# A change to a kernel

A Trainium2 kernel in raw Bass. Each change is traced through the code before it is run; then its result is given, and at the end why.

## The inputs

From the reference program:

~~~python
D_MODEL = 1024
BATCH = 1
SEQ = 256
DEPTH = 1
GRID_W = 64
CTX_LEN = 256
FNET_DIM = 512
FNET_GROUPS = 4
FNET_GROUP_DIM = FNET_DIM // FNET_GROUPS
HG_DIM = 512
HG_HEADS = 4
HG_HEAD_DIM = HG_DIM // HG_HEADS
HG_CHUNK = 16
D_FF = 2816
CONV_K = 3
N_MOD = 6
EPS = 1e-6
OFF_FNET = 0
OFF_Q = OFF_FNET + FNET_DIM
OFF_FF = OFF_Q + HG_DIM
OFF_FB = OFF_FF + HG_DIM
OFF_I = OFF_FB + HG_DIM
OFF_G = OFF_I + HG_DIM
OFF_GA = OFF_G + HG_DIM
OFF_GB = OFF_GA + D_MODEL
IN_DIM = OFF_GB + D_MODEL
N_MEM = 256
MIX_WIDTH = D_MODEL
POOL_WIDTH = MIX_WIDTH // 2
POOL_GROUPS = 4
POOL_GROUP_DIM = POOL_WIDTH // POOL_GROUPS
POOL_WINDOWS = (2, 4, 8, 16)
GLA_VALUE_WIDTH = MIX_WIDTH - POOL_WIDTH
GLA_KEY_WIDTH = GLA_VALUE_WIDTH // 2
GLA_HEADS = 4
GLA_DK = GLA_KEY_WIDTH // GLA_HEADS
GLA_DV = GLA_VALUE_WIDTH // GLA_HEADS
GLA_GATE_RANK = 16
GLA_GATE_NORMALIZER = 16.0
GLA_CHUNK = 64
OFF_Q_2 = POOL_WIDTH
OFF_K = OFF_Q_2 + GLA_KEY_WIDTH
OFF_V = OFF_K + GLA_KEY_WIDTH
def setup_inputs(seed=0):
    out = dict(first_inputs(seed))
    for name, value in second_inputs(seed + 1).items():
        if name != "x":
            out[name + "_2"] = value
    return out
def setup_inputs(seed=0):
    import zlib
    import numpy as np
    out = dict(_drawn_inputs(seed))
    spreads = {}
    factors = {'ctx': 3.802,
     'c_ctx': 3.253,
     'hg_lb': 8.0,
     'hg_onorm_g': 3.762,
     'ffn_conv_b': 7.614,
     'gk_b_2': 3.334,
     'gla_norm_w_2': 2.92,
     'norm_xattn_w_2': 8.0,
     'norm_mem_w_2': 6.968,
     'ffn_conv_b_2': 45.449,
     'norm_ffn_w_2': 8.0}
    for name, (base, spread) in spreads.items():
        noise = np.random.default_rng([zlib.crc32(name.encode()), seed]).standard_normal(out[name].shape)
        drawn = base * np.exp(spread * noise) if base else spread * noise
        out[name] = jnp.asarray(drawn.astype(out[name].dtype))
    for name, factor in factors.items():
        out[name] = (out[name] * factor).astype(out[name].dtype)
    return out
~~~

## The kernel

This version passes the check below. Parts that the changes do not touch are left out, as marked.

~~~python
import itertools
import numpy as np
import concourse.bass as bass
from concourse import mybir
from contextlib import ExitStack
F32 = mybir.dt.float32
F32R = mybir.dt.float32r
U8 = mybir.dt.uint8
ALU = mybir.AluOpType
ACT = mybir.ActivationFunctionType
AX = mybir.AxisListType.X
KT = 8
L = 256
# ... lines 14 to 30 left out
IN_Q, IN_FF, IN_G, IN_GA = 4, 8, 20, 24
# ... lines 32 to 44 left out
AHEAD = ("down", "w_out2", "wo")
# ... lines 46 to 65 left out
    def ffn(up, down, beside=()):
# ... lines 67 to 82 left out
    for kind, n in FILL:
# ... lines 84 to 118 left out
NCH = len(CHUNKS)
INDEX = {(name, n, k0): j for j, (name, n, k0, _) in enumerate(CHUNKS)}
def ch(name, n, k0=0):
    return INDEX[name, n, k0]
LAST_IN = ("w_in", IN_GA + 15)
def low_by():
    out = []
    for j, (name, n, _, _) in enumerate(CHUNKS):
        if name == "up" and n in (0, 1, NFF):
            out.append("dve")
        elif (name == "up2" and n in (0, 1, NFF)) or (name, n) == ("down2", NFF - 2):
            out.append("dve")
        elif name in ("up", "down", "up2", "down2") or (name == "wk" and n in (4, 5)) or (name == "wv" and n < 2):
            out.append("pool")
        elif (name, n) == ("w_in2", 16):
            out.append("pool")
        elif j <= ch("w_in", IN_Q + 3):
            out.append("dve")
        elif j <= ch(*LAST_IN):
            out.append("dve")
        elif name in ("w_a", "w_b") or (name == "w_out" and n == 0):
# ... lines 140 to 149 left out
    def up(self, event):
        assert self.order[self.n] == event, (event, self.order[self.n])
        self.n += 1
        return self.sem
# ... lines 154 to 156 left out
    def up(self):
        self.n += 1
        return self.sem
# ... lines 160 to 162 left out
    def wait_ge(self, signal, event):
        if signal is None:
            return
        value = event if isinstance(signal, Steps) else signal.at[event]
        if self.passed.get(id(signal), 0) < value:
            self.e.wait_ge(signal.sem, value)
            self.passed[id(signal)] = value
class Ring:
    def __init__(self, n):
        self.until, self.n, self.slot = [(None, None)] * n, 0, {}
    def take(self, key, signal, event):
        assert key not in self.slot, key
        i = self.n % len(self.until)
        self.n += 1
        free, self.until[i] = self.until[i], (signal, event)
        self.slot[key] = i
        return i, free
# ... lines 180 to 182 left out
def program(nc, D):
    with ExitStack() as ctx:
        M = {}
        def put(name, kb, shape, dt=F32):
            M[name] = nc.alloc_sbuf_tensor_at(name, shape, dt, offset=MEM0 + int(kb * 1024))
# ... lines 188 to 216 left out
        put("sq", 84, [128, 2, 512])
        put("ht", 88, [128, 2, 512])
        Z = 94
        put("maskf", Z + 100, [128, 1280])
        put("ada_sc", Z + 44, [128, 8, 8, 256])
        put("arow", Z + 108, [128, 2, 256])
        put("cs", Z + 110, [128, 8, 32])
        put("hr", Z + 32, [128, 2, 512])
# ... lines 225 to 230 stand in the diff
        put("kk", Z + 48, [128, 2, 2, 4, L])
        put("near", 88, [128, 4, L])
        put("T", Z + 56, [128, 2048])
        put("mh", Z + 48, [128, 8, L], F32R)
        put("ml", Z + 56, [128, 8, L], F32R)
        put("Q2", Z + 64, [128, 2, 4, L])
        put("qx", Z + 72, [128, 4, L])
        put("V", Z + 76, [128, 4, 512])
        put("gab", Z + 84, [128, 16, L])
# ... lines 240 to 244 left out
        put("Gs", Z + 100, [128, 4, L])
# ... lines 246 to 294 left out
        banks = [psum[:, i, :] for i in range(8)]
        def signal(name, events=(0,), step=1):
            return Signal(ctx.enter_context(nc.semaphore(f"s_{name}")), events, step)
        def landed(name, events=(0,)):
            return signal(f"l_{name}", events, 16)
        class S:
# ... lines 301 to 310 left out
            chunk = signal("chunk", range(NCH))
# ... lines 312 to 327 left out
            hi = signal("hi", range(NCH))
# ... lines 329 to 335 left out
            hch = signal("hch", range(KT))
# ... lines 337 to 343 left out
            gab = signal("gab", range(16))
            sqo = signal("sqo", ("h0", "h1", "g0", "g1"))
            fm = signal("fm", [("PP", g) for g in range(4)] + [("hi", g) for g in range(4)])
            ybh = signal("ybh", range(2))
            memx = signal("memx", [(v, k) for k in MEM_ORDER for v in ("sq", "scaled", "hi")])
# ... lines 349 to 356 left out
            xh = signal("xh", [(name, j) for name in AHEAD for j in range(8)])
# ... lines 358 to 378 left out
            hcl = signal("hcl", range(KT))
# ... lines 380 to 383 left out
            pick = signal("pick", SCAN)
            upd = signal("upd", range(7))
            Qf = signal("Qf")
            Gs = signal("Gs", range(4))
            on = signal("on", [(f, h) for f in range(2) for h in range(4)])
            yb = signal("yb", [(0, n) for n in range(2)] + [(1, h) for h in range(4)])
            fml = signal("fml", range(4))
# ... lines 391 to 396 stand in the diff
            sums = signal("sums", [(name, j) for name in RESIDUALS for j in range(1, 8)])
            hn = signal("hn", range(8))
            h2l = signal("h2l", range(8))
            taps = signal("taps", FTILES)
            glu = signal("glu", FPAIRS)
            gl = signal("gl", FPAIRS)
# ... lines 403 to 431 left out
        lin_ring, aux_ring = Ring(4), Ring(4)
        def col(name, i=0, n=1):
            return vec[:, VOFF[name] + i:VOFF[name] + i + n]
        def lin_bank(key):
            return banks[lin_ring.slot[key]]
# ... lines 437 to 441 left out
        def lo(j):
            return (S.lo_dve if LOW_BY[j] == "dve" else S.lo_pool), j
# ... lines 444 to 468 left out
        def up_bank(f, i):
            return banks[gate_bank[i]] if f else lin_bank((f, i))
# ... lines 471 to 482 left out
        def last_chunk(kind, n):
            if kind == "fnet":
                return ch("w_in_t", 2 * n + 1)
            return ch("w_in", (IN_G if kind == "g" else IN_GA) + n)
# ... lines 487 to 533 left out
        def pe(e):
            w = Engine(e)
            def weights(c):
                return tuple(x[:, c % HL, :].rearrange("p (k n) -> p k n", k=8) for x in (whi, wlo))
            def lin(name, n, ps, x, free=(None, None), beside=None, late=False):
                c = ch(name, n)
                wh, wl = weights(c)
                xh, xl, high, high_event, low, low_event = x
                w.wait_ge(*free)
                w.wait_ge(S.hi, c)
                for k in range(KTILES[name]):
                    w.wait_ge(high, high_event(k))
                    e.matmul(ps, wh[:, k, :], xh(k), start=k == 0, stop=False)
                    if not late:
                        w.wait_ge(*lo(c))
                        e.matmul(ps, wl[:, k, :], xh(k), start=False, stop=False)
                    w.wait_ge(low, low_event(k))
                    t = e.matmul(ps, wh[:, k, :], xl(k), start=False, stop=k == KTILES[name] - 1 and not late)
                    if beside and k == 2:
                        beside()
                if late:
                    w.wait_ge(*lo(c))
                    for k in range(KTILES[name]):
                        t = e.matmul(ps, wl[:, k, :], xh(k), start=False, stop=k == KTILES[name] - 1)
                t.then_inc(S.chunk.up(c))
            def lins(columns, x, lag):
                xh, xl, high, high_event, low, low_event = x
                cs = [ch(name, n) for name, n, _, _ in columns]
                for c, (_, _, _, free) in zip(cs, columns):
                    w.wait_ge(*free)
                    w.wait_ge(S.hi, c)
                for k in range(KT + lag):
# ... lines 566 to 572 left out
                    if k >= lag:
                        for c, (_, _, ps, _) in zip(cs, columns):
                            w.wait_ge(*lo(c))
                            t = e.matmul(ps, weights(c)[1][:, k - lag, :], xh(k - lag), start=False,
                                         stop=k - lag == KT - 1)
                            if k - lag == KT - 1:
                                t.then_inc(S.chunk.up(c))
            def lin_parts(columns, x, cut, between=None, one_bank=False):
                xh, xl, high, high_event, low, low_event = x
                for part in (range(cut), range(cut, KT)):
                    for name, n, ps, free in columns:
                        c = ch(name, n)
                        wh, wl = weights(c)
                        w.wait_ge(*free)
                        w.wait_ge(S.hi, c)
# ... lines 588 to 593 left out
                        w.wait_ge(*lo(c))
                        for k in part:
                            t = e.matmul(ps, wl[:, k, :], xh(k), start=False, stop=k == KT - 1, skip_group_check=one_bank)
                        if part[-1] == KT - 1:
                            t.then_inc(S.chunk.up(c))
                        elif between and name == columns[0][0] and n == columns[0][1]:
                            between()
            def lin_tok(name, n, outs, x, frees):
                xh, xl, high, high_event, low, low_event = x
                for half in range(2):
                    c = ch(name, 2 * n + half)
                    wh, wl = (v[:, c % HL, :].rearrange("p (k n) -> p k n", n=256) for v in (whi, wlo))
                    w.wait_ge(S.hi, c)
                    for m in range(2 * len(outs)):
# ... lines 608 to 611 left out
                        for k4 in range(4):
                            k = 4 * half + k4
                            w.wait_ge(high, high_event(k))
                            e.matmul(ps, xh(k)[:, sl], wh[:, k4, :], start=k == 0 and m % 2 == 0, stop=False,
                                     skip_group_check=True)
                            w.wait_ge(low, low_event(k))
                            e.matmul(ps, xl(k)[:, sl], wh[:, k4, :], start=False, stop=False, skip_group_check=True)
                        w.wait_ge(*lo(c))
                        for k4 in range(4):
                            k = 4 * half + k4
                            t = e.matmul(ps, xh(k)[:, sl], wl[:, k4, :], start=False, stop=k == KT - 1,
                                         skip_group_check=True)
                    t.then_inc(S.chunk.up(c))
            def lin_rows(name, chunks, last, outs, x, frees, ready):
                xh, xl, high, high_event, low, low_event = x
                for n in chunks:
                    c = ch(name, n)
                    wh, wl = (v[:, c % HL, :].rearrange("p (k n) -> p k n", n=512) for v in (whi, wlo))
                    w.wait_ge(S.hi, c)
                    for m, ps in enumerate(outs):
# ... lines 632 to 640 left out
                        w.wait_ge(*lo(c))
# ... lines 642 to 646 left out
                    t.then_inc(S.chunk.up(c))
# ... lines 648 to 664 left out
            hc_x = (lambda k: M["hch"][:, k, 0:L], lambda k: M["hcl"][:, k, 0:L],
                    S.hch, lambda k: k, S.hcl, lambda k: k)
            mn = (lambda k: M["mnh"][:, k, :], lambda k: M["mnl"][:, k, :],
                  S.memx, lambda k: ("hi", k), S.mnl, lambda k: k)
            def of(hi, lo, high, high_event, low, low_event):
                return (lambda k: M[hi][:, k, :], lambda k: M[lo][:, k, :], high, high_event, low, low_event)
            def ahead(name):
                return of("h2h", "h2l", S.xh, lambda k: (name, k), S.xl, lambda k: (name, k))
# ... lines 673 to 680 left out
            for half in range(2):
                t = e.matmul(banks[2 + half], one_row, M["crow"][:, half * 512:half * 512 + 512], start=True, stop=True)
                lin_ring.until[2 + half] = (S.rowc, "cb")
# ... lines 684 to 702 left out
            for j in range(TOGETHER):
                slot, free = lin_ring.take(("ff", j), S.sgf, j)
                columns.append((ch("w_in", IN_FF + j), banks[slot][:, :], free))
            xh, xl, high, high_event, low, low_event = hc_all
            def step(k, which, between=None, lag=2):
                for c, ps, free in (columns[j] for j in which):
                    if k == 0:
                        w.wait_ge(*free)
                        w.wait_ge(S.hi, c)
                    w.wait_ge(high, high_event(k))
                    e.matmul(ps, weights(c)[0][:, k, :], xh(k), start=k == 0, stop=False)
                if between:
                    between()
                for c, ps, _ in (columns[j] for j in which):
                    if k >= lag:
                        w.wait_ge(*lo(c))
                        e.matmul(ps, weights(c)[1][:, k - lag, :], xh(k - lag), start=False, stop=False)
                for c, ps, _ in (columns[j] for j in which):
                    w.wait_ge(low, low_event(k))
                    e.matmul(ps, weights(c)[0][:, k, :], xl(k), start=False, stop=False)
                if k == KT - 1:
                    for c, ps, _ in (columns[j] for j in which):
                        for k in range(KT - lag, KT):
                            t = e.matmul(ps, weights(c)[1][:, k, :], xh(k), start=False, stop=k == KT - 1)
                        t.then_inc(S.chunk.up(c))
# ... lines 728 to 731 left out
            for i in range(2):
                w.wait_ge(S.ssx, f"half{i}")
                for m in range(4):
                    t = e.matmul(banks[6][:, m:m + 1], M["sqs"][:, 4 * i, m * 128:m * 128 + 128], ones[:, 0:1],
                                 start=i == 0 and m == 0, stop=i == 1, skip_group_check=True)
# ... lines 737 to 769 left out
            for i in range(4):
                aux_ring.until[i] = (S.hcl, KT - 1)
            for j in range(TOGETHER, 8):
                slot, free = lin_ring.take(("ff", j), S.sgf, j)
                lin("w_in", IN_FF + j, banks[slot][:, :], hc_all, free, late=j < TOGETHER + 2)
            slots = [lin_ring.take(("V", m), S.V, m) for m in range(4)]
            lin_rows("w_in_t", range(4, 8), 7, [banks[s] for s, _ in slots], hc_all, [f for _, f in slots],
                     [("V", m) for m in range(3)])
            for h in range(4):
                slot, free = lin_ring.take(("q", h), S.qx, h)
                lin("w_in", IN_Q + h, banks[slot][:, 0:L], hc_x, free)
            fnet = []
            def filler(kind, n):
                if kind == "fnet":
                    if n == 0:
# ... lines 785 to 793 stand in the diff
                    slot, free = aux_ring.take(("kcT", d, s), S.kcT, 2 * d + s)
                    w.wait_ge(*free)
                    for h in range(4):
                        t = e.transpose(banks[4 + slot][:, h * 128:h * 128 + 128],
                                        M["kk"][:, 1, d, h, s * 128:s * 128 + 128], ident[:, :])
                    t.then_inc(S.keyT.up(2 * d + s))
            for kind, n in BESIDE[0]:
                filler(kind, n)
# ... lines 802 to 833 left out
            for v in range(7):
# ... lines 835 to 846 left out
                for i, (kind, n) in enumerate(BESIDE[v + 1]):
                    if v == 6 and i == 2:
                        halves()
                    filler(kind, n)
# ... lines 851 to 870 left out
            for g in range(4):
                slot, free = lin_ring.take(("tok", g), S.fm, ("PP", g))
# ... lines 873 to 879 left out
            for g in range(4):
                slot, free = lin_ring.take(("dim", g), S.fml, g)
# ... lines 882 to 887 left out
            fm = of("fmh", "fml", S.fm, lambda k: ("hi", k), S.fml, lambda k: k)
            yb = of("ybh", "ybl", S.ybh, lambda k: k // 2, S.ybl, lambda k: k // 2)
            merged = of("mh", "ml", S.mh, lambda k: k, S.ml, lambda k: k)
            for j in range(8):
                slot, free = lin_ring.take(("w_a", j), S.ga, j)
                lin("w_a", j, banks[slot][:, 0:L], fm, free)
                slot, free = lin_ring.take(("w_b", j), S.ml, j)
                lin("w_b", j, banks[slot][:, 0:L], yb, free)
            def residual(name, x, turns=0, cut=KT - 1, between=None):
                columns = []
                for j in range(turns):
                    slot, free = lin_ring.take((name, j), S.xnew, (name, j))
# ... lines 900 to 902 left out
                for j in range(turns, 8):
                    slot, free = lin_ring.take((name, j), S.xnew, (name, j))
                    lin(name, j, banks[slot][:, 0:L], x, free, late=j < 3)
            def mem_key(j, beside=None):
                slot, free = lin_ring.take(("wk", j), S.kT, j)
                lin("wk", j, banks[slot][:, 0:L], mn, free, beside)
# ... lines 909 to 926 left out
            def lin_wide(name, n, ps, free, beside=None):
                c = ch(name, n)
                wh, wl = weights(c)
                w.wait_ge(*free)
                w.wait_ge(S.hi, c)
                for k in range(KT):
                    w.wait_ge(S.xh, ("wo", k))
# ... lines 934 to 938 left out
                w.wait_ge(*lo(c))
                for k in range(KT):
                    t = e.matmul(ps[:, 0:L], wl[:, k, :], M["h2"][:, k, 0, :], start=False, stop=k == KT - 1,
                                 skip_group_check=True)
                t.then_inc(S.chunk.up(c))
# ... lines 944 to 957 left out
            def slab(f, down, k):
                c = ch(down, k)
                wh, wl = weights(c)
                gh, gl = M["gh"][:, k % GRING, :], M["gl"][:, k % GRING, :]
                w.wait_ge(S.hi, c)
                w.wait_ge(S.gh, (f, k))
                for j in range(8):
# ... lines 965 to 969 left out
                    w.wait_ge(*lo(c))
# ... lines 971 to 975 left out
                t.then_inc(S.chunk.up(c))
            def slabs(f, down, ks):
                for k in ks:
                    w.wait_ge(S.hi, ch(down, k))
                    w.wait_ge(S.gh, (f, k))
                for j in range(8):
                    ps = down_at(f, j)
                    for k in ks:
                        c = ch(down, k)
                        wh, wl = weights(c)
                        gh, gl = M["gh"][:, k % GRING, :], M["gl"][:, k % GRING, :]
                        e.matmul(ps, wh[:, j, :], gh, start=False, stop=False, skip_group_check=True)
                        w.wait_ge(*lo(c))
# ... lines 989 to 991 left out
                        if j == 7:
                            t.then_inc(S.chunk.up(c))
# ... lines 994 to 997 left out
            def slab_rows(ks):
                for k in ks:
                    w.wait_ge(S.hi, ch("down2", k))
                    w.wait_ge(S.gh, (1, k))
                for b in range(4):
# ... lines 1003 to 1011 left out
                    for k in ks:
                        c = ch("down2", k)
                        wh, wl = whi[:, c % HL, cols], wlo[:, c % HL, cols]
# ... lines 1015 to 1018 left out
                        w.wait_ge(*lo(c))
                        t = e.matmul(y_at(b), gh, wl, start=False, stop=k == NFF - 1, skip_group_check=True)
                        if b == 3:
                            t.then_inc(S.chunk.up(c))
# ... lines 1023 to 1170 left out
        def act(e):
            w = Engine(e)
            at = [0]
            def splits(upto):
                for j in range(at[0], min(upto, NCH)):
                    name, n, k0, k1 = CHUNKS[j]
                    w.wait_ge(S.w[j % RAW], j)
                    if j >= HL:
                        w.wait_ge(S.chunk, j - HL)
                    e.activation(whi[:, j % HL, 0:(k1 - k0) * 128], raw[:, j % RAW, 0:(k1 - k0) * 128],
                                 ACT.Copy).then_inc(S.hi.up(j))
# ... lines 1182 to 1184 left out
            def by_row(key, out, bank):
                w.wait_ge(S.spread, key)
                e.activation(out, bank, ACT.Copy).then_inc(S.by_row.up(key))
# ... lines 1188 to 1199 left out
            def mem_step(k):
# ... lines 1201 to 1210 left out
                e.activation(ht, memT[:, k, :], ACT.Copy,
                             scale=col("norm_mem_w_2", k)).then_inc(S.memx.up(("scaled", k)))
                w.wait_ge(S.memx, ("scaled", k))
                e.activation(M["mnh"][:, k, :], ht, ACT.Copy).then_inc(S.memx.up(("hi", k)))
            def mem_key(j):
                splits(ch("wk", j) + HL)
                w.wait_ge(S.chunk, ch("wk", j))
                w.wait_ge(S.ada, 47)
                e.activation(M["kT"][:, j, :], lin_bank(("wk", j))[:, 0:L], ACT.Copy).then_inc(S.kT.up(j))
            def mem_value(n):
                splits(ch("wv", 2 * n) + HL)
                splits(ch("wv", 2 * n + 1) + HL)
                w.wait_ge(S.chunk, ch("wv", 2 * n + 1))
                w.wait_ge(S.inv, "mem")
                for m in range(2):
                    e.activation(M["vM"][:, m, n * 256:n * 256 + 256], lin_bank(("wv", n))[:, m * 256:m * 256 + 256],
                                 ACT.Copy, scale=rc("mem")[:, m:m + 1]).then_inc(S.vM.up((n, m)))
# ... lines 1228 to 1248 left out
            e.activation(M["cb"][:, :], c_rows, ACT.Copy).then_inc(S.rowc.up("cb"))
# ... lines 1250 to 1252 left out
            def row(k):
# ... lines 1254 to 1256 left out
                e.activation(M["arow"][:, k % 2, :], mod_row(k), ACT.Copy).then_inc(S.arow.up(k))
            def operand(k):
                w.wait_ge(S.modk, k)
                w.wait_ge(S.xr, k)
                if k > 1:
                    w.wait_ge(S.hcl, k - 2)
# ... lines 1263 to 1266 left out
                e.activation(M["hch"][:, k, :], ht_bank(k), ACT.Copy).then_inc(S.hch.up(k))
# ... lines 1268 to 1279 left out
            for j in range(8):
                c = ch("w_in", IN_FF + j)
                splits(c + HL)
                w.wait_ge(S.chunk, c)
                w.wait_ge(*sq_free["ff", j])
                e.activation(sq_at(("ff", j)), lin_bank(("ff", j))[:, :], ACT.Sigmoid).then_inc(S.sgf.up(j))
# ... lines 1286 to 1288 left out
            for m in range(4):
                w.wait_ge(*((S.tokens, ("V", m)) if m < 3 else (S.chunk, ch("w_in_t", 7))))
                e.activation(M["V"][:, m, :], lin_bank(("V", m))[:, :], ACT.Copy).then_inc(S.V.up(m))
            for h in range(4):
                c = ch("w_in", IN_Q + h)
                splits(c + HL)
                w.wait_ge(S.chunk, c)
                w.wait_ge(*sq_free["q", h])
                e.activation(sq_at(("q", h))[:, 0:L], lin_bank(("q", h))[:, 0:L], ACT.Sigmoid).then_inc(S.sg.up(("q", h)))
            for d in range(2):
                for s in range(2):
                    w.wait_ge(S.keyT, 2 * d + s)
                    e.activation(M["kcT"][:, d, s, :, :], heads_of(aux_bank(("kcT", d, s))[:, :]),
                                 ACT.Copy).then_inc(S.kcT.up(2 * d + s))
            for d in range(2):
                w.wait_ge(S.state, d)
                e.activation(M["S0"][:, d, :, :], heads_of(aux_bank(("S0", d))[:, :]), ACT.Copy).then_inc(S.S0.up(d))
            def near(v):
                w.wait_ge(*((S.score, (v - 1, 1)) if v else (S.fk, ("k", 7))))
                if v:
                    w.wait_ge(S.upd, v - 1)
                for odd in range(2):
                    out, src = (x.rearrange("p h (n a c) -> p (h n) a c", a=2, c=1 << v)[:, :, odd, :]
                                for x in (M["near"], M["kk"][:, 0, odd, :, :]))
# ... lines 1313 to 1318 stand in the diff
                if kind == "fnet":
                    splits(c - 1 + HL)
                splits(c + HL)
                ps = lin_bank((kind, n))
                if kind == "fnet":
                    w.wait_ge(S.mask, 0)
                    for m in range(2 * n):
                        w.wait_ge(*((S.chunk, c) if m else (S.tokens, "fnet")))
                        e.activation(M["FN"][:, m, :], lin_bank(("fnet", m))[:, :], ACT.Copy).then_inc(S.FN.up(m))
                    continue
                w.wait_ge(S.chunk, c)
                if kind == "g":
# ... lines 1331 to 1339 stand in the diff
                    w.wait_ge(*sq_free["heads", f, n])
                    e.activation(sq_at(("heads", f, n)), aux_bank(("o", f, n))[:, :],
                                 ACT.Square).then_inc(S.sqo.up(names[n]))
                for n in range(2):
                    w.wait_ge(S.total, names[n])
                    root(names[n], aux_bank(names[n])[:, 0:4])
            def yb_high(n):
                w.wait_ge(S.yb, (0, n))
                e.activation(M["ybh"][:, 2 * n:2 * n + 2, :].rearrange("p a b -> p (a b)"), aux_bank(f"h{n}")[:, :],
                             ACT.Copy).then_inc(S.ybh.up(n))
# ... lines 1350 to 1352 left out
            for g in range(4):
                w.wait_ge(S.dft_mm, ("tok", g))
                e.activation(M["PP"][:, g, :], lin_bank(("tok", g))[:, :], ACT.Copy).then_inc(S.fm.up(("PP", g)))
                if g == 2:
                    yb_high(0)
                elif g == 3:
# ... lines 1359 to 1362 left out
            for g in range(4):
                w.wait_ge(S.dft_mm, ("dim", g))
                e.activation(M["fmh"][:, g, :], lin_bank(("dim", g))[:, 0:L], ACT.Copy).then_inc(S.fm.up(("hi", g)))
            mem_step(6)
            mem_step(7)
            for j in range(8):
# ... lines 1369 to 1371 left out
                e.activation(M["mh"][:, j, :], lin_bank(("w_b", j))[:, 0:L], ACT.Copy).then_inc(S.mh.up(j))
# ... lines 1373 to 1392 left out
            def residual(name):
                if name != "down":
                    splits(ch(name, 0) + HL)
                for j in range(8):
# ... lines 1397 to 1401 left out
                    if name in AHEAD:
                        if j == 0:
                            w.wait_ge(S.chunk, H2_READ[name])
                            w.wait_ge(S.const, "fgm")
                        w.wait_ge(S.xnew, (name, j))
                        e.activation(M["h2h"][:, j, :], xT[:, j, :], ACT.Copy,
                                     scale=gain_of(name)(j)).then_inc(S.xh.up((name, j)))
# ... lines 1409 to 1427 left out
            def cut(f, i):
                if i >= GRING:
                    w.wait_ge(S.chunk, ch("down2" if f else "down", i - GRING))
                w.wait_ge(S.glu, (f, i))
                e.activation(M["gh"][:, i % GRING, :], g_at(f, i), ACT.Copy).then_inc(S.gh.up((f, i)))
            def low_part(i, v):
                w.wait_ge(S.chunk, ch("up2", i + v * NFF))
                if i > 1:
                    w.wait_ge(S.value, i - 2)
                e.activation(M["sq"][:, i % 2, v * L:v * L + L], (value_bank[i] if v else up_bank(1, i))[:, L:2 * L],
                             ACT.Copy).then_inc(S.half.up((i, v)))
            def ffn(f, up, down):
                w.wait_ge(S.conv, 0)
                for i in range(NFF):
# ... lines 1442 to 1455 left out
                    else:
                        w.wait_ge(S.chunk, ch(up, i + NFF))
# ... lines 1458 to 1500 left out
            for m in range(2):
                w.wait_ge(*((S.chunk, ch("w_in2_t", 3)) if m else (S.tokens, "V2")))
                e.activation(M["V2"][:, m, :], lin_bank(("V2", m))[:, :], ACT.Copy,
                             scale=rc("rsd")[:, m:m + 1]).then_inc(S.V2.up(m))
            for h in range(4):
                if h == 3:
                    for g in range(4):
                        w.wait_ge(S.pooled, g)
                        e.activation(M["cth"][:, g, :], ht_at(("pooled", g)), ACT.Copy).then_inc(S.cth.up(g))
# ... lines 1510 to 1515 left out
            for h in range(4):
                w.wait_ge(S.yb, (1, h))
                e.activation(M["cth"][:, 4 + h, :], M[("zb", "az")[h // 2]][:, (h % 2) * L:(h % 2) * L + L],
                             ACT.Copy).then_inc(S.cth.up(4 + h))
# ... lines 1520 to 1523 left out
            def turn(h):
# ... lines 1525 to 1527 left out
                e.activation(M["PT"][:, h % 2, :], aux_bank(("turned", h))[:, :], ACT.Copy).then_inc(S.PT.up(h))
            def mix(h):
                w.wait_ge(S.att, ("mix", h))
                e.activation(M["oh"][:, 2 * h:2 * h + 2, :].rearrange("p a b -> p (a b)"), lin_bank(("mix", h))[:, :],
                             ACT.Copy).then_inc(S.oh.up(h))
# ... lines 1533 to 1564 left out
            for b in range(4):
                w.wait_ge(*((S.summed, (1, b)) if b < 3 else (S.chunk, ch("down2", NFF - 1))))
# ... lines 1567 to 1575 left out
        def dve(e):
# ... lines 1577 to 1579 left out
            def tt(out, a, b, op):
                return e.tensor_tensor(out, a, b, op)
# ... lines 1582 to 1584 left out
            def los(upto):
                for j in range(at[0], min(upto, NCH)):
                    if LOW_BY[j] == "dve":
                        w.wait_ge(S.hi, j)
# ... lines 1589 to 1602 left out
            def add_squares(name, j, n=L):
# ... lines 1604 to 1609 left out
                tt(acc, acc, sq_at((name, j))[:, 0:n], ALU.add).then_inc(S.sums.up((name, j)))
# ... lines 1611 to 1619 left out
            e.tensor_scalar(M["ab1"][:, :], col("ada_b", 8, 8), 1.0, None, ALU.add).then_inc(S.ab1.up(0))
# ... lines 1621 to 1623 left out
            def add(i, j, key):
                tt(M["sqs"][:, i, :], M["sqs"][:, i, :], M["sqs"][:, j, :], ALU.add).then_inc(S.ssx.up(key))
            for i in (0, 4):
                w.wait_ge(S.sqx, i + 1)
                add(i, i + 1, f"{i}{i + 1}")
                w.wait_ge(S.sqx, i + 3)
                add(i + 2, i + 3, f"{i + 2}{i + 3}")
                w.wait_ge(S.ssx, f"{i + 2}{i + 3}")
                add(i, i + 2, f"half{i // 4}")
            inverse("x")
            def modulation(k):
# ... lines 1635 to 1640 left out
                e.tensor_scalar(mod[:, k, :], t[:, 0, :], col("ada_b", k), None, ALU.add)
                e.tensor_scalar(amul[:, k, :], t[:, 1, :], M["ab1"][:, k:k + 1], col("norm1_g", k), ALU.add,
                                ALU.mult).then_inc(S.modk.up(k))
            def scaled(k):
                w.wait_ge(S.modk, k)
                w.wait_ge(S.xr, k)
                if k > 1:
                    w.wait_ge(S.hcl, k - 2)
                e.tensor_scalar(ht_bank(k)[:, 0:L], M["xr"][:, k, 0:L], amul[:, k, 0:1], mod[:, k, 0:1], ALU.mult,
                                ALU.add).then_inc(S.scaled.up(k))
            def operand_low(k):
                w.wait_ge(S.hch, k)
                tt(M["hcl"][:, k, :], ht_bank(k), M["hch"][:, k, :].bitcast(F32), ALU.subtract).then_inc(S.hcl.up(k))
# ... lines 1654 to 1686 left out
            tt(lbs[:, 0:4], lbs[:, 4:8], lbs[:, 8:12], ALU.add).then_inc(own())
# ... lines 1688 to 1692 left out
            e.tensor_scalar(lbs[:, 16:20], lbs[:, 12:16], -1.0, 1.0, ALU.mult, ALU.add).then_inc(S.lb.up("lb"))
            f, kk, qx, Q2 = M["f"], M["kk"], M["qx"], M["Q2"]
            w.wait_ge(S.hcl, 7)
            for j in range(8):
# ... lines 1697 to 1699 left out
                e.tensor_scalar(f[:, :, d, h, :], sq_at(("ff", j)).rearrange("p (w t) -> p w t", w=2),
                                lbs[:, 16 + h:17 + h], lbs[:, 12 + h:13 + h], ALU.mult,
                                ALU.add).then_inc(S.fk.up(("f", j)))
                w.wait_ge(S.fk, ("f", j))
                e.tensor_scalar(kk[:, :, d, h, :], f[:, :, d, h, :], -1.0, 1.0, ALU.mult,
                                ALU.add).then_inc(S.fk.up(("k", j)))
                los(ch("w_in", IN_FF + j) + HL + 1)
# ... lines 1707 to 1720 left out
            los(ch("w_in", IN_Q + 3) + 1)
            for _ in range(4):
                ada_step()
            for h in range(4):
                los(ch("w_in", IN_Q + h) + HL)
                w.wait_ge(S.sg, ("q", h))
                tt(qx[:, h, :], lin_bank(("q", h))[:, 0:L], sq_at(("q", h))[:, 0:L], ALU.mult).then_inc(S.qx.up(h))
            w.wait_ge(S.kc, 1)
            tt(M["ksum"][:, :, :], kk[:, 0, 0, :, :], kk[:, 0, 1, :, :], ALU.add).then_inc(S.scan_in.up("ksum"))
# ... lines 1730 to 1735 left out
            def pick(key, s, m):
                w.wait_ge(S.score, key)
                e.copy_predicated(A[:, s, :, s * 128:s * 128 + 128],
                                  mask[:, m * 128:m * 128 + 128].unsqueeze(1).broadcast_to((128, 4, 128)),
                                  heads_of(aux_bank(key)[:, :])).then_inc(S.pick.up(key))
            def gate_value(n):
# ... lines 1742 to 1747 stand in the diff
                pick(f"diag{s}", s, 7)
            def beside(fill):
                for kind, n in fill:
                    if kind == "fnet":
                        los(last_chunk(kind, n) - 1 + HL)
# ... lines 1753 to 1758 stand in the diff
                size = 1 << v
                for s in range(2):
                    w.wait_ge(S.pick, (v - 1, s) if v else f"diag{s}")
                    pick((v, s), s, v)
                T, T2, nb = tots(v), tots(v + 1), 4 * L // (2 * size)
                def blocks(x, odd):
# ... lines 1765 to 1789 left out
            def gated(i, h, squared, buf, gain, gate):
# ... lines 1791 to 1793 left out
                stt(buf[:, c], aux_bank(("o", i, h // 2))[:, c], gain, gate, ALU.mult, ALU.mult).then_inc(S.on.up((i, h)))
            def head(h):
                w.wait_ge(S.Gs, h)
                gated(0, h, f"h{h // 2}", M["hr"][:, h // 2, :], col("hg_onorm_g", h), M["Gs"][:, h, :])
# ... lines 1798 to 1818 left out
            for g in range(4):
                w.wait_ge(S.fm, ("hi", g))
                tt(M["fml"][:, g, :], lin_bank(("dim", g))[:, 0:L], M["fmh"][:, g, :].bitcast(F32),
                   ALU.subtract).then_inc(S.fml.up(g))
            def merged_low(j):
                w.wait_ge(S.mh, j)
                tt(M["ml"][:, j, :], lin_bank(("w_b", j))[:, 0:L], M["mh"][:, j, :].bitcast(F32),
                   ALU.subtract).then_inc(S.ml.up(j))
            for j in range(8):
                ga, gb, ps = M["gab"][:, j, :], M["gab"][:, 8 + j, :], lin_bank(("w_b", j))[:, 0:L]
                w.wait_ge(S.chunk, ch("w_a", j))
                w.wait_ge(S.gab, j)
                tt(ga, lin_bank(("w_a", j))[:, 0:L], ga, ALU.mult).then_inc(S.ga.up(j))
                if j:
                    merged_low(j - 1)
                w.wait_ge(S.chunk, ch("w_b", j))
                w.wait_ge(S.gab, 8 + j)
# ... lines 1836 to 1838 left out
                tt(ps, ps, ga, ALU.add).then_inc(S.merged.up(j))
# ... lines 1840 to 1843 left out
            for j in range(8):
                los(ch("w_out", j) + HL)
                w.wait_ge(S.chunk, ch("w_out", j))
                stt(xT[:, j, :], lin_bank(("w_out", j))[:, 0:L], mod[:, 16 + j, 0:1], xT[:, j, :], ALU.mult,
                    ALU.add).then_inc(S.xnew.up(("w_out", j)))
# ... lines 1849 to 1852 left out
            stt(amul[:, :, 0], mod[:, 32:40, 0], 1.0, col("norm2_g", 0, 8), ALU.add, ALU.mult).then_inc(S.mod.up("amul2"))
# ... lines 1854 to 1857 left out
            def h2_low(k):
                w.wait_ge(S.h2h, k)
                stt(M["h2l"][:, k, :], ht_at(("hn", k)), mod[:, 24 + k, 0:1], M["h2h"][:, k, :].bitcast(F32), ALU.add,
# ... lines 1861 to 1880 left out
            def ffn(f, up):
                others = TAPS1 if f else TAPS2
                for i in range(NFF):
                    tiles = [(i, 2 * i), (i + NFF, 2 * i + 1)]
                    if f:
# ... lines 1886 to 1889 left out
                        tt(both[:, L:2 * L], value[:, 0:L], M["sq"][:, i % 2, L:2 * L], ALU.add).then_inc(S.value.up(i))
# ... lines 1891 to 1914 left out
            def residual(name):
                def low(j):
                    w.wait_ge(S.xh, (name, j))
# ... lines 1918 to 1923 left out
                for j in range(8):
                    if name == "down":
                        ps = down_at(0, j)
                        w.wait_ge(*((S.summed, (0, j | 1)) if j < 6 else (S.chunk, ch(name, NFF - 1))))
                    else:
# ... lines 1929 to 1931 left out
                        w.wait_ge(S.chunk, ch(name, j))
# ... lines 1933 to 1965 left out
            stt(rc("rsd"), rc("rs1"), EPS, ps[:, 2:4], ALU.mult, ALU.add).then_inc(S.both.up(0))
# ... lines 1967 to 1969 left out
            def raw2(n, out, ps, rows=128):
                los(ch("w_in2", n) + HL)
                w.wait_ge(S.chunk, ch("w_in2", n))
# ... lines 1973 to 1991 left out
            e.tensor_tensor_scan(cs2[:, :], M["rm"][:, :, :].rearrange("p a b -> p (a b)"), lg[:, :], 0.0, ALU.mult,
                                 ALU.add).then_inc(S.logg.up("sum"))
# ... lines 1994 to 2015 left out
            tt(s2[:, :, 1:272], pp[:, :, 1:272], pp[:, :, 0:271], ALU.add).then_inc(own())
            w.wait_ge(own_dve, own_dve.n)
            tt(s4[:, :, 3:272], s2[:, 1:4, 3:272], s2[:, 1:4, 1:270], ALU.add).then_inc(own())
            w.wait_ge(own_dve, own_dve.n)
            los(ch("w_in2_t", 1) + HL)
            tt(s8[:, :, 7:272], s4[:, 1:3, 7:272], s4[:, 1:3, 3:268], ALU.add).then_inc(own())
            w.wait_ge(own_dve, own_dve.n)
            tt(s16[:, :, 15:272], s8[:, 1:2, 15:272], s8[:, 1:2, 7:264], ALU.add).then_inc(own())
# ... lines 2024 to 2096 left out
            def low_mix(h):
                w.wait_ge(S.oh, h)
                oh, ol = (x[:, 2 * h:2 * h + 2, :].rearrange("p a b -> p (a b)") for x in (M["oh"], M["ol"]))
                tt(ol, lin_bank(("mix", h))[:, :], oh.bitcast(F32), ALU.subtract).then_inc(S.ol.up(h))
            for h in range(4):
                for n in (2 * h, 2 * h + 1):
                    los(ch("wq", n) + HL)
                    w.wait_ge(S.chunk, ch("wq", n))
                    tt(M["qT"][:, n, :], lin_bank(("wq", n))[:, 0:L], M["rsd1"][:, :], ALU.mult).then_inc(S.qT.up(n))
# ... lines 2106 to 2129 left out
            for m in range(2):
                part = M["ysum"][:, 2 * m:2 * m + 1]
                w.wait_ge(S.ysq, 2 * m)
                e.tensor_scalar(part, part, 1.0 / 1024, EPS, ALU.mult, ALU.add).then_inc(S.ys.up(m))
# ... lines 2134 to 2140 left out
        def pool(e):
            w = Engine(e)
            at = [0]
            def los(upto):
                for j in range(at[0], min(upto, NCH)):
                    if LOW_BY[j] == "pool":
                        w.wait_ge(S.hi, j)
# ... lines 2148 to 2155 left out
            def mem_low(k):
                if k != MEM_ORDER[0]:
# ... lines 2158 to 2162 left out
                    e.tensor_tensor(acc, acc, sq_at(("memsq", k))[:, 0:L], ALU.add).then_inc(S.summ.up(k))
                w.wait_ge(S.memx, ("hi", k))
# ... lines 2165 to 2173 left out
            w.wait_ge(S.xh, ("down", 7))
# ... lines 2175 to 2180 left out
        def sync(e):
            w = Engine(e)
            at = [0]
            def loads(upto):
                for j in range(at[0], min(upto, NCH)):
                    name, n, k0, k1 = CHUNKS[j]
                    if j >= RAW:
                        w.wait_ge(*lo(j - RAW))
# ... lines 2189 to 2252 left out
            w.wait_ge(S.xh, ("down", 7))
# ... lines 2254 to 2355 left out
~~~

## The check

Each version is built for the chip and then run in the instruction-level simulator with its race detector on. The run must end, and the outputs must be finite and agree with the reference within bounds. A version can fail by a data race, a semaphore race, a deadlock, NaN or inf, wrong values, a read of memory that it has not written, or a refusal by the build. The simulator fills memory that was never written with NaN and refuses most reads of bytes that still belong to an earlier tile.

## Change 1, to the kernel above

~~~diff
--- before.py
+++ after.py
@@ -225,6 +225,7 @@
         put("xg", Z, [128, 8, L])
         put("hch", Z, [128, 8, 512], F32R)
         put("hcl", Z + 16, [128, 8, 512], F32R)
+        put("hc2", Z, [128, 2, 8, 512], F32R)
         put("memT", Z + 36, [128, 8, L])
         put("f", Z + 32, [128, 2, 2, 4, L])
         put("A", Z + 40, [128, 2, 4, L])
@@ -391,6 +392,8 @@
             ga = signal("ga", range(8))
             ybl = signal("ybl", range(2))
             gb = signal("gb", range(8))
+            gsum = signal("gsum", range(16))
+            gpart = signal("gpart", range(16))
             merged = signal("merged", range(8))
             ml = signal("ml", range(8))
             xnew = signal("xnew", [(name, j) for name in RESIDUALS for j in range(8)])
@@ -785,9 +788,25 @@
                         fnet.extend(lin_ring.take((kind, m), S.FN, m) for m in range(2))
                     lin_rows("w_in_t", (2 * n, 2 * n + 1), 3, [banks[s] for s, _ in fnet], hc_x, [f for _, f in fnet],
                              ["fnet"])
+                elif kind == "g":
+                    slot, free = lin_ring.take((kind, n), S.Gs, n)
+                    lin("w_in", IN_G + n, banks[slot][:, 0:L], hc_x, free)
                 else:
-                    slot, free = lin_ring.take((kind, n), *{"g": (S.Gs, n), "gate": (S.gab, n)}[kind])
-                    lin("w_in", (IN_G if kind == "g" else IN_GA) + n, banks[slot][:, 0:L], hc_x, free)
+                    slot, free = lin_ring.take((kind, n), S.gsum, n)
+                    gate_wide(n, banks[slot], free)
+            def gate_wide(n, ps, free):
+                c = ch("w_in", IN_GA + n)
+                wh, wl = weights(c)
+                w.wait_ge(*free)
+                w.wait_ge(S.hi, c)
+                for k in range(KT):
+                    e.matmul(ps.rearrange("p (v t) -> p v t", v=2), wh[:, k, :], M["hc2"][:, :, k, 0:L], start=k == 0,
+                             stop=False, skip_group_check=True)
+                w.wait_ge(*lo(c))
+                for k in range(KT):
+                    t = e.matmul(ps[:, 0:L], wl[:, k, :], xh(k)[:, 0:L], start=False, stop=k == KT - 1,
+                                 skip_group_check=True)
+                t.then_inc(S.chunk.up(c))
             w.wait_ge(S.kc, 1)
             for d in range(2):
                 for s in range(2):
@@ -1313,6 +1332,9 @@
                     t = e.activation(out, src, ACT.Copy)
                 t.then_inc(S.near.up(v))
             near(0)
+            def gate(n):
+                w.wait_ge(S.gsum, n)
+                e.activation(M["gab"][:, n, :], M["gab"][:, n, :], ACT.Sigmoid).then_inc(S.gab.up(n))
             second = {fill[1]: v for v, fill in enumerate(BESIDE) if 0 < v < 7}
             for kind, n in FILL:
                 c = last_chunk(kind, n)
@@ -1331,9 +1353,13 @@
                     e.activation(M["Gs"][:, n, :], ps[:, 0:L], ACT.Sigmoid).then_inc(S.sg.up(("g", n)))
                 else:
                     w.wait_ge(S.score, "diag1")
-                    e.activation(M["gab"][:, n, :], ps[:, 0:L], ACT.Sigmoid).then_inc(S.gab.up(n))
+                    e.activation(M["gab"][:, n, :], ps[:, L:2 * L], ACT.Copy).then_inc(S.gpart.up(n))
                 if (kind, n) in second:
                     near(second[kind, n])
+                if kind == "gate" and n >= 3:
+                    gate(n - 3)
+            for n in range(13, 16):
+                gate(n)
             def heads(f, names):
                 for n in range(2):
                     w.wait_ge(S.heads, (f, n))
@@ -1742,6 +1768,10 @@
                 ps, g = lin_bank(("g", n)), M["Gs"][:, n, :]
                 w.wait_ge(S.sg, ("g", n))
                 tt(g, ps[:, 0:L], g, ALU.mult).then_inc(S.Gs.up(n))
+            def gate_sum(n):
+                ps = lin_bank(("gate", n))
+                w.wait_ge(S.gpart, n)
+                tt(M["gab"][:, n, :], ps[:, 0:L], M["gab"][:, n, :], ALU.add).then_inc(S.gsum.up(n))
             w.wait_ge(S.scan_in, "A1")
             w.wait_ge(S.mask, 0)
             for s in range(2):
@@ -1753,6 +1783,8 @@
                     los(last_chunk(kind, n) + HL)
                     if kind == "g":
                         gate_value(n)
+                    if kind == "gate":
+                        gate_sum(n)
                 ada_step()
             beside(BESIDE[0])
             for v in range(7):
~~~

### Trace

1. The diff, hunk by hunk.
 - `hc2`, F32R `[128, 2, 8, 512]` at `Z`, is a new name over existing bytes.
 - New signals `gsum` and `gpart`, 16 events each.
 - PE: kind `g` keeps `lin`. Kind `gate` uses `gate_wide`, filling a 512-column bank, with its ring slot freed by `S.gsum`.
 - ACT: `gate(n)` applies Sigmoid in place on `gab`. The fill loop copies the bank's upper half to `gab` (`gpart`) and calls `gate(n - 3)`, then 13 to 15 after the loop.
 - DVE: `gate_sum(n)` adds the bank's lower half to `gab` (`gsum`) and is called in `beside`.

2. Bytes under `hc2`. One `v` plane is 8 × 512 × 4 = 16384 bytes, or 16 KiB. `hch` is at `Z` and `hcl` at `Z + 16`, both `[128, 8, 512]`. So `hc2[:, 0, k, 0:L]` is `hch[:, k, 0:L]`, and `hc2[:, 1, k, 0:L]` is `hcl[:, k, 0:L]`. The extent ends at `Z + 32`, before `f`. The added name takes no new space. The view's step between planes is 4096 elements, and the partition comes from dim 0 alone. The operand is laid out correctly.

3. Are these bytes written before `gate_wide` reads them, since it has no wait on `S.hch` or `S.hcl`? The PE earlier runs `lin("w_in", IN_FF + j, ..., hc_all, ...)`, which waits on the high and low events for every k. The `q` columns run through `hc_x`, with `S.hch` and `S.hcl` up to 7. The same queue has passed both, so the reads are ordered. Their end is still marked by `S.chunk.up(c)` on the last matmul. The old `lin` read both operands in the same gate columns, so their lifetime reaches no later chunk than before.

4. Which `xh` does `gate_wide` use? The function binds none, so it takes the one in `pe`, set by `xh, xl, high, high_event, low, low_event = hc_all`. Its definition is left out, but `xh(k)` is used as a 512-column moving operand there, and the new code slices `[:, 0:L]`. `hc_x` takes the same `0:L` part of `hch`. No printed line rebinds it in `pe` itself; the other unpackings are inside nested functions.

5. PSUM arithmetic. For k = 0, `start=True` writes columns 0 to 511, exactly 2 KiB and one bank. For k = 1 to 7 the columns accumulate. Columns 0 to 255 hold wh·xh and columns 256 to 511 hold wh·xl. The second loop adds wl·xh to columns 0 to 255 with `start=False`. By the Trainium skill's page on PSUM, a matmul without `first_mm` adds where the bits are set, and the first matmul set all 512 columns. Nothing else starts a group in that bank. The sum of halves is wh·xh + wh·xl + wl·xh, the same three products as `lin`. The upper half gets no matmul with `stop=True`; that page says `last_mm` has no observable effect, and `skip_group_check=True` is passed.

6. Weight readiness. `w.wait_ge(S.hi, c)` precedes wh and `w.wait_ge(*lo(c))` precedes wl. `S.chunk.up(c)` sits on the last wl matmul, so weights are not recycled early.

7. The bank between engines. ACT passes `w.wait_ge(S.chunk, c)`, then reads `ps[:, L:2 * L]` and increments `gpart`. DVE waits `S.gpart, n`, then reads `ps[:, 0:L]`. Could the two readers collide in one bank? The increment is attached to the ACT read, so DVE starts after it completes. DVE has no direct chunk wait, but `gpart` follows it. The slot is released by `gsum`, the later reader. With four slots, a take after gates 0 to 3 waits on `gsum` 0, after both reads. The `tok` takes wait the same way on the final gates.

8. `gab` row n. ACT writes the copy (`gpart`), DVE adds in place after it (`gsum`), and ACT applies Sigmoid after `S.gsum, n` and increments `gab`. The consumer waits `S.gab, j` and `S.gab, 8 + j`. Each link waits on its predecessor. The first write still follows `w.wait_ge(S.score, "diag1")`. The new DVE add has only one PSUM input; the copy reads PSUM and writes SBUF. Both are legal.

9. Event order. `Signal.up` asserts the order. The old code raised `gab` in fill order against `range(16)`, so gates run 0 to 15. `gpart` and `gsum` follow it. `gate` calls are 0 at n = 3, 5 at n = 8, 12 at n = 15, then 13, 14, 15. All 16 appear once, in order. Each semaphore has one incrementing engine.

10. Can ACT and DVE block each other? At gate 3 ACT has raised `gpart` 0 to 3 and waits `gsum` 0. DVE reaches gate 0 after `los(last_chunk + HL)`, whose `S.hi` values ACT produced by `splits(c + HL)` for that item. The trailing gates 13 to 15 come after `gpart` 15. These local waits close.

11. Harder case: ACT calls `near(v)` after `BESIDE[v][1]`, and it waits `S.upd, v - 1`. If DVE ran the whole of `BESIDE[v]` before that update, a third gate would wait for a `gpart` behind `near(v)`. The position of `upd` relative to `beside(BESIDE[v + 1])` is in left-out lines, as are the list lengths. The printed lines form no cycle. Since `near(v)` precedes `gate(n - 3)`, the added ACT wait does not delay the near copy of its own item.

12. PE ring waits now depend on DVE. A take needs the item four back, which is at least one short fill list earlier unless a list is long. `halves()` inside the last list and its waits are left out. The printed order gives DVE the picks of level v before later work, and `g` slots were already released from this same `beside`. No cycle is shown.

13. Two more semaphores are taken. The total cannot be formed from the printed lines.

14. Weighing. Layout, accumulation, bank ordering and event order all close. The riskiest new access is DVE's read of `ps[:, 0:L]` beside ACT's read of the same bank, closed by `w.wait_ge(S.gpart, n)`, with reuse closed by the ring's `S.gsum`. What remains is a possible cycle through `upd` and the fills in unseen lines. The forecast is a pass, with deadlock the main residual risk.

Verdict before the run: it passes the check (chance of passing: 80 in 100).

### Result

The version read memory that it had not written, or went out of bounds.

~~~text
RuntimeError: Attempt to read data for sbuf tensor hc2_87 (id: 44) accessed memory that's potentially conflicting with
  - hch_85 (line 187, 
~~~

## Trying a fix

The message refuses a read of `hc2_87`, id 44, because bytes it touches belong to `hch_85`; line 187 belongs to `hch_85` and is the allocation inside `put`. The text is cut after that line number, so any further entry is unseen. ACT writes `M["hch"]`, DVE writes `M["hcl"]`, and nothing writes `M["hc2"]`. The added `put("hc2", Z, ...)` makes a third tensor, and `gate_wide` reads `M["hc2"][:, :, k, 0:L]` through it. Equal addresses and passed semaphores do not make the bytes its own. A repair that keeps the wide read must give writers and the wide read one tensor. Allocating `hc2` once and making `hch` and `hcl` its planes 0 and 1 mends every use at the definition and keeps the 512-column operand. The change adds no other overlaid name.

~~~diff
--- before.py
+++ after.py
@@ -224,7 +224,6 @@
         put("hr", Z + 32, [128, 2, 512])
         put("xg", Z, [128, 8, L])
-        put("hch", Z, [128, 8, 512], F32R)
-        put("hcl", Z + 16, [128, 8, 512], F32R)
         put("hc2", Z, [128, 2, 8, 512], F32R)
+        M["hch"], M["hcl"] = (M["hc2"][:, v, :, :] for v in range(2))
         put("memT", Z + 36, [128, 8, L])
         put("f", Z + 32, [128, 2, 2, 4, L])
~~~

Every write through `hch` or `hcl` now lands in `hc2`, so the wide read meets bytes of its own tensor. The planes keep their addresses, 16 KiB apart, their shapes and their dtype, and no space is added. The risks are a left-out line that needs an allocated tensor rather than a slice, and a later fault in the new gate waits or the unseen binding of `xh`. The printed uses all slice the names, so a pass is likelier. Chance of passing: 82 in 100.

The patched version passed the check.

The run confirms that one allocation with two planes satisfies the check, and that the unseen waits and the binding of `xh` did not fail it. The patch moves no byte and adds no wait, so it only quiets the check while the program's accesses stay as they were; the patched version was not run on a chip. It gives up no part of the change, and the printed lines show no other place to mend.

## Why change 1 failed

The deciding rule is the stated check, which "refuses most reads of bytes that still belong to an earlier tile"; the run of change 1 shows that ownership follows the allocated tensor and not the address alone. Before the change, the gate columns went through `lin` with `hc_x`, which read each operand under the name that wrote it.

An instruction operand is a start address with steps and counts, by the Trainium skill's page on SBUF, and ACT and DVE had written the data, which the PE queue had already waited for. A chip would likely read the intended values from this access even before the repair.

The trace in hindsight. Step 2 stopped short. It worked out that `hc2` covers `hch` and `hcl` byte for byte, then ended with "The added name takes no new space" and "The operand is laid out correctly". Both statements hold, and the patched version keeps that layout. The slip was to take equal addresses as enough for the bytes to be readable under any name. The wording of the check, together with the printed writers `e.activation(M["hch"][:, k, :], ht_bank(k), ACT.Copy)` and `tt(M["hcl"][:, k, :], ...)`, pointed to the refusal before the run.

Step 3 asked who writes the bytes before the read, but tested only order and not the name. Step 14 then ranked the bank shared by ACT and DVE as the riskiest access, although the `hc2` read was the new one without a writer of its own.

The remaining worry of step 11 about a cycle is not borne out: the patched version keeps all those waits and passes.

To carry over. When a change reads existing bytes through a newly allocated tensor, look for a write under that same name before the read. Under this check matching addresses and correct waits are not enough for most reads; for those, the view written and the view read must be slices of one allocation.
